# A change to a kernel

A Trainium2 kernel in raw Bass. Each change is traced through the code before it is run; then its result is given, and at the end why.

## The inputs

From the reference program:

~~~python
D_MODEL = 1024
BATCH = 1
SEQ = 512
DEPTH = 1
ATTN_HEADS = 8
ATTN_KV_HEADS = 2
ATTN_HEAD_DIM = 64
Q_PER_KV = ATTN_HEADS // ATTN_KV_HEADS
WINDOW = 128
ATTN_BLOCK = WINDOW
ATTN_WIDTH = ATTN_HEADS * ATTN_HEAD_DIM
KV_WIDTH = ATTN_KV_HEADS * ATTN_HEAD_DIM
HGRN_HEADS = 4
HGRN_KEY_DIM = 128
HGRN_VAL_DIM = 128
HGRN_WIDTH = HGRN_HEADS * HGRN_VAL_DIM
HGRN_KEY_WIDTH = HGRN_HEADS * HGRN_KEY_DIM
HGRN_CHUNK = 32
MIX_WIDTH = ATTN_WIDTH + HGRN_WIDTH
IN_SPLITS = [ATTN_WIDTH, KV_WIDTH, KV_WIDTH, HGRN_KEY_WIDTH, HGRN_KEY_WIDTH, HGRN_WIDTH, HGRN_WIDTH]
IN_WIDTH = sum(IN_SPLITS)
N_GROUPS = 4
EXPERTS_PER_GROUP = 8
N_EXPERTS = N_GROUPS * EXPERTS_PER_GROUP
TOP_K = 2
EXPERT_FF = D_MODEL // 4
NORM_EPS = 1e-6
NEG_INF = -1e30
CTX_LEN = 256
GRID_W = 64
SGU_WIDTH = 1024
SGU_GROUPS = 8
SGU_GROUP_DIM = SGU_WIDTH // SGU_GROUPS
CHUNK = 128
TINY_DIM = 64
ATTN_BLOCK_2 = 128
ROPE_BASE = 10000.0
NA_HEADS = 16
NA_HEAD_DIM = 32
NA_WIDTH = NA_HEADS * NA_HEAD_DIM
def setup_inputs(seed=0):
    out = dict(first_inputs(seed))
    for name, value in second_inputs(seed + 1).items():
        if name != "x":
            out[name + "_2"] = value
    return out
def setup_inputs(seed=0):
    import zlib
    import numpy as np
    out = dict(_drawn_inputs(seed))
    spreads = {}
    factors = {'ln1_pre': 2.955,
     'ln1_post': 3.207,
     'ln2_post': 13.303,
     'attn_out_norm': 3.31,
     'hgrn_lb': 8.0,
     'hgrn_out_norm': 3.701,
     'b_router_group': 8.0,
     'b_router_expert': 3.698,
     'b_in_2': 15.474,
     'sgu_ln_b_2': 82.647,
     'na_rpb_2': 29.793,
     'attn_sinks': 8.0,
     'ctx_2': 25.84,
     'b_ada_2': 3.023,
     'sgu_ln_g_2': 9.554,
     'sgu_b_s_2': 9.303,
     'c_ctx_2': 6.795,
     'tiny_w_o_2': 3.37,
     'b_router_2': 3.001}
    for name, (base, spread) in spreads.items():
        noise = np.random.default_rng([zlib.crc32(name.encode()), seed]).standard_normal(out[name].shape)
        drawn = base * np.exp(spread * noise) if base else spread * noise
        out[name] = __import__('jax').numpy.asarray(drawn.astype(out[name].dtype))
    for name, factor in factors.items():
        out[name] = (out[name] * factor).astype(out[name].dtype)
    return out
~~~

## The kernel

This version passes the check below. Parts that the changes do not touch are left out, as marked.

~~~python
import concourse.bass as bass
from concourse import mybir
from contextlib import ExitStack
F32 = mybir.dt.float32
F32R = mybir.dt.float32r
BF16 = mybir.dt.bfloat16
I32 = mybir.dt.int32
U32 = mybir.dt.uint32
ALU = mybir.AluOpType
ACT = mybir.ActivationFunctionType
AXX = mybir.AxisListType.X
EPS = 1e-6
# ... lines 13 to 26 left out
        self.make, self.counting, self.sems, self.stages = make, True, {}, []
    def sem(self, name):
        if self.counting:
            return None
        if name not in self.sems:
            self.sems[name] = self.make(name)
        return self.sems[name]
class Stage:
    def __init__(self, book, name):
        self.book, self.name, self.at, self.count = book, name, {}, {}
        book.stages.append(self)
    def up(self, who, *key, by=1):
        self.count[who] = self.count.get(who, 0) + by
        if self.book.counting:
            assert key not in self.at, (self.name, key)
            self.at[key] = (who, self.count[who])
        assert self.at[key] == (who, self.count[who])
        return self.book.sem(f"{self.name}_{who}"), by
    def to(self, *key):
        if self.book.counting:
            return None, 0
        who, value = self.at[key]
        return self.book.sem(f"{self.name}_{who}"), value
# ... lines 50 to 52 left out
    def wait_ge(self, sem, value):
        if sem is not None and self.seen.get(id(sem), 0) < value:
            self.eng.wait_ge(sem, value)
            self.seen[id(sem)] = value
class Slot:
    def __init__(self, ring, at, ap, free, name):
        self.ring, self.at, self.ap, self.free, self.name = ring, at, ap, free, name
    def up(self):
        return self.ring.stage.up(f"slot{self.ring.lane.get(self.at, self.at)}", *self.name, by=16)
    @property
    def landed(self):
        return self.ring.stage.to(*self.name)
class Ring:
    def __init__(self, book, name, bufs):
        self.book, self.bufs, self.stage, self.table, self.lane = book, list(bufs), Stage(book, name), {}, {}
        self.reset()
    def reset(self):
        self.until = [[] for _ in self.bufs]
        self.order = list(range(len(self.bufs)))
    def turn(self, stage, key, out, order=None):
        order = self.order if order is None else order
        at = order.pop(0)
        order.append(at)
        free = [st.to(*key) for st, key in self.until[at]]
        self.until[at] = [(stage, out)]
        self.table[(stage.name, key)] = at
        return Slot(self, at, self.bufs[at], free, (stage.name,) + key)
    def of(self, stage, *key):
        at = self.table.get((stage.name, key), 0) if self.book.counting else self.table[(stage.name, key)]
        return Slot(self, at, self.bufs[at], None, (stage.name,) + key)
def cut(ap, k):
    return ap.rearrange("p (a b) -> p a b", a=k)
def bc(ap, shape):
    return ap.broadcast_to(shape)
def build(nc, a, out):
    ctx = ExitStack()
    with ctx:
        book = Book(lambda name: ctx.enter_context(nc.semaphore(name)))
        ARENA = 53000
        A_AT = (nc.sbuf_base + 63) // 64 * 64
        A = nc.alloc_sbuf_tensor_at("arena", [128, ARENA], F32, offset=A_AT)
        psum = [ctx.enter_context(nc.psum_tensor(f"ps{i}", [128, 512], F32))[:, :] for i in range(8)]
        banks = Ring(book, "bank", psum)
        top = [0]
        def mem(n, at=None):
            if at is None:
                at = top[0]
                top[0] += n
            assert at + n <= ARENA
            return A[:, at:at + n]
        def tensor_at(name, n, dt, word):
            return nc.alloc_sbuf_tensor_at(name, [128, n], dt, offset=A_AT + 4 * word)[:, :]
        def dram(name, shape):
            return nc.dram_tensor(name, shape, F32, kind="Internal").ap()
        NS = 6
        slots = [mem(2048) for _ in range(NS)]
        X_AT = top[0]
        X = mem(4096)
        HT_AT = top[0]
        HT = mem(4096)
        ACC_AT = top[0]
        ACC = mem(4096)
        SCR_AT = top[0]
        SCR = mem(4096)
# ... lines 117 to 121 left out
        ident = mem(128)
# ... lines 123 to 152 left out
        LOW = top[0] = (top[0] + 15) // 16 * 16
# ... lines 154 to 160 left out
        MORE1 = [HT_AT, HT_AT + 2048, SCR_AT, ACC_AT, ACC_AT + 2048]
# ... lines 162 to 168 stand in the diff
                     tensor_at(f"wl{tag}{q}", 1024, F32R, at + 2048 * q + 1024)) for q in range(2)]
        def pair_tiles(tag, hi_at, lo_at):
            return [[tensor_at(f"{tag}{n}{k}", 512, F32R, o + 512 * k) for k in range(8)]
                    for n, o in (("hi", hi_at), ("lo", lo_at))]
        HP1 = pair_tiles("h1", HT_AT, ACC_AT)
        W1S = halves("a", SCR_AT)
# ... lines 175 to 179 left out
        at = LOW
# ... lines 181 to 185 left out
        def stage(name):
            return Stage(book, name)
# ... lines 188 to 190 left out
        def pe_mm(pe, pairs, o, start=True, stop=True, check=False):
            for i, (l, r) in enumerate(pairs):
                z = pe.matmul(o, l, r, start=start and i == 0, stop=stop and i == len(pairs) - 1, skip_group_check=check)
            return z
# ... lines 195 to 207 left out
        def pe_turn(pe, w, st, tag, k, srcs, out, nt=4, order=None):
# ... lines 209 to 214 left out
        def sp_weight(sp, w, st, i, src, n, out, order=None):
            s = ring.turn(st, ("w", i), out, order)
            for f in s.free:
                w.wait_ge(*f)
            sp.dma_start(s.ap[:, 0:n], src).then_inc(*s.up())
        def act_hi(act, w, st, i, q, W, n, need=()):
# ... lines 221 to 228 left out
        def dve_lo(dve, w, st, i, q, W, n):
# ... lines 230 to 232 left out
            hi, lo = (v[:, 0:n // 2] for v in W[q])
            dve.tensor_tensor(lo, s.ap[:, q * (n // 2):(q + 1) * (n // 2)], hi.bitcast(F32), ALU.subtract).then_inc(
                *st.up("dve", "lo", i, q))
        def three(st, mv):
            (sh, sl), (mh, ml) = st, mv
            return [(sh, mh), (sh, ml), (sl, mh)]
        def pe_feat(pe, w, st, i, q, js, W, H, n=2048, order=None):
            wh, wl = (cut(v[:, 0:n // 2], 4) for v in W[q])
            w.wait_ge(*st.to("lo", i, q))
            for j in js:
# ... lines 243 to 247 left out
                pairs = []
# ... lines 249 to 252 left out
        def pe_tokm(pe, w, st, i, q, c0, c1, W, H, bias=None, n=2048, order=None, between=None, need=None):
            wh, wl = (cut(v[:, 0:n // 2], 4) for v in W[q])
# ... lines 255 to 293 left out
        ADA = [(a["ada1"], MOD1, bada1, 1), (a["ada2"], MOD2, bada2, 2)]
# ... lines 295 to 307 left out
        def sp_ada(sp, w, n, order=None):
# ... lines 309 to 346 left out
        def dve_ada(dve, w, n):
            layer, sec, half = PAIRS[n]
            _, MOD, bias, width = ADA[layer]
# ... lines 350 to 357 left out
        def dve_spread(dve, w, st, tag, layer, sec, G, need=()):
            dve_diag(dve, w, st, tag, layer, sec, G, need)
            dve_spread_rows(dve, w, st, tag, G)
        def dve_diag(dve, w, st, tag, layer, sec, G, need=()):
            _, MOD, _, width = ADA[layer]
# ... lines 363 to 374 left out
        def pe_spread(pe, w, st, tag, G, order=None):
# ... lines 376 to 413 left out
        def act_norm_split(act, w, st, G, S, H, ks):
            w.wait_ge(*st.to("G", ks[0] // 4))
            for k in ks:
                if k % 2 == 0:
# ... lines 418 to 420 left out
                    act.activation(split_full(k), banks.of(st, "n", "T", k).ap, ACT.Identity, bias=S[:, k:k + 1],
                                   scale=G[:, k:k + 1]).then_inc(*st.up("act", "full", k))
                w.wait_ge(*st.to("full", k))
                act.activation(H[0][k], split_full(k), ACT.Copy).then_inc(*st.up("act", "hhi", k))
        def dve_scale_cols(dve, w, st, key, layer, sec, j, g, dst):
            _, MOD, _, width = ADA[layer]
            w.wait_ge(*ada.to(*mod_of(layer, sec)))
# ... lines 428 to 434 stand in the diff
            dve.memset(ones_b, 1.0).then_inc(*cst.up("dve", "bf", 0))
            dve.tensor_copy(ltri_b, ltri).then_inc(*cst.up("dve", "bf", 1))
            for v in range(2):
                dve.tensor_scalar(cut(iotaD[:, 128 * v:128 * v + 128], 2), bc(iota128[:, 64 * v:64 * v + 64].unsqueeze(1), [128, 2, 64]),
                                  1.0, None, ALU.add).then_inc(*cst.up("dve", "slots", v))
            for t in range(4):
                dve.memset(TOKC[:, t, 1:2], 256.0 * t - 1024.0).then_inc(*cst.up("dve", "tile", t))
                dve.tensor_scalar(TOKC[:, t, 0:1], p, 2.0, None, ALU.mult).then_inc(*cst.up("dve", "tok", t))
            dve.tensor_scalar(KHC[:, 1:2], p, 64.0, -1.0, ALU.is_ge, ALU.mult).then_inc(*cst.up("dve", "h", 0))
# ... lines 444 to 452 left out
        V = cut(take(512), 4)
# ... lines 454 to 458 left out
        PT = cut(slots[5], 16)
        LBR = take(1024)
        KD = cut(take(2048), 4)
# ... lines 462 to 468 stand in the diff
            for i, (dst, src) in enumerate(((ALB, a["alibi"]), (LBR[:, 0:512], row("attn_norm")),
                                            (LBR[:, 512:1024], row("hgrn_norm")))):
                pool.dma_start(dst, src).then_inc(*ld.up("alb", "alb", i, by=16))
        def dve_floor(dve, w):
# ... lines 473 to 475 left out
            dve.tensor_tensor(e0, lb2[:, 0:4], lbm, ALU.subtract).then_inc(*w1.up("dve", "e0"))
            dve.tensor_tensor(e1, lb2[:, 4:8], lbm, ALU.subtract).then_inc(*w1.up("dve", "e1"))
# ... lines 478 to 496 left out
        at1, hg, wo = stage("at"), stage("hg"), stage("wo")
# ... lines 498 to 1023 left out
        n2 = stage("n2")
        RB, TB1, MB1 = [0, 1, 2, 3], [4, 5], [6]
        def pe_rows_tile(pe, w, st, lhs, t):
            for half in range(2):
                b = banks.turn(st, ("r", t, half), ("y", t, half), RB)
                for f in b.free:
                    w.wait_ge(*f)
                for i in (2 * half, 2 * half + 1):
                    s = ring.of(st, "w", i)
                    w.wait_ge(*s.landed)
                    wv = cut(s.ap, 8)
                    z = pe_mm(pe, [(lhs[:, k, t * 128:(t + 1) * 128], wv[:, k, :]) for k in range(8)],
                              b.ap[:, i % 2 * 256:(i % 2 + 1) * 256])
                z.then_inc(*st.up("pe", "r", t, half))
        def pe_tile_turn(pe, w, st, t, xn, nt=4):
# ... lines 1039 to 1057 left out
        def pe_tile_major(pe, w, st, t, halves=range(2)):
# ... lines 1059 to 1120 left out
        def act_tile_major(act, w, st, t, H, halves=range(2)):
# ... lines 1122 to 1203 left out
        at = LOW + 1024
# ... lines 1205 to 1297 left out
        def act_router1(act, w):
# ... lines 1299 to 1301 left out
            w.wait_ge(*n2.to("ez"))
# ... lines 1303 to 1308 stand in the diff
        YBALL = take(512 * NY)
        YB = [YBALL[:, 512 * i:512 * i + 512] for i in range(NY)]
# ... lines 1311 to 1317 stand in the diff
        LTMP, LPL, LROW = take(8), take(2), take(2).bitcast(I32)
        DSP = take(1024)
        at = (at + 15) // 16 * 16
# ... lines 1321 to 1323 left out
        WREST = [take(256) for _ in range(2)]
# ... lines 1325 to 1328 left out
        assert at <= ARENA
        class Experts:
            def __init__(self, tag, E, V, K, S, mask, maskr, weights, H, gu, dn, Y):
                self.tag, self.E, self.V, self.K, self.S = tag, E, V, K, S
# ... lines 1333 to 1341 stand in the diff
                    v = DSP[:, used[0]:used[0] + n]
# ... lines 1343 to 1347 left out
                self.oe, self.sta, self.pad, self.base, self.b1, self.pairs = (tk(1) for _ in range(6))
                self.tab, self.tabB, self.nov = tk(128).bitcast(I32), tk(128), tk(1).bitcast(I32)
                self.RW = RWT[:, 0:24 * E].rearrange("p (t e j) -> p t e j", t=4, j=6)
# ... lines 1351 to 1357 stand in the diff
                    self.lpb = [tensor_at(f"lpb{j}", 512, BF16, X_AT + 3584 + 256 * j) for j in range(2)]
# ... lines 1359 to 1492 left out
        def dve_rows(dve, w, x, q):
# ... lines 1494 to 1498 left out
            dve.tensor_scalar(s1, GI[:, 2 * q:2 * q + 2], float(x.K), x.KH, ALU.mult, ALU.add).then_inc(*st.up("dve", "s1", q))
            w.wait_ge(*st.to("s1", q))
            dve.tensor_tensor(SI[:, 2 * q:2 * q + 2], s1, v[:, :, 2], ALU.add).then_inc(*st.up("dve", "si", q))
# ... lines 1502 to 1513 stand in the diff
            pool.indirect_dma_start(x.Y, bass.IndirectOffsetOnAxis(ap=SI[:, u:u + 1], axis=0), YB[u % NY], None,
                                    bounds_check=1024 * x.K - 1, oob_is_err=False).then_inc(
                *x.st.up(f"yo{u % NY}", "yo", u, by=16))
        def pe_xrows(pe, w, x, e):
            for v in range(x.V):
                u = x.V * e + v
                b = banks.turn(x.st, ("xt", u), ("xe", u), BX)
                for f in b.free:
# ... lines 1522 to 1538 stand in the diff
                if i < 2:
                    s = ring.turn(x.st, ("gu", e, i), ("g", e, 0) if x.V == 1 and i == 0 else ("g", e))
# ... lines 1541 to 1557 left out
                flags[e] = pe.value_load(x.big[0:1, e:e + 1], min_val=0, max_val=1)
        def pe_gate(pe, w, x, e):
# ... lines 1560 to 1566 stand in the diff
            for f in b.free:
                w.wait_ge(*f)
            w.wait_ge(*s0.landed)
            w.wait_ge(*st.to("xe", x.V * e))
            if x.V == 1:
                pe_gate_part(pe, b.ap, X[:, 0:512], wk, range(4), 0).then_inc(*st.up("pe", "g", e, 0))
                w.wait_ge(*s1.landed)
                pe_gate_part(pe, b.ap, X[:, 0:512], wk, range(4, 8), 0).then_inc(*st.up("pe", "g", e))
                return
            w.wait_ge(*s1.landed)
            w.wait_ge(*st.to("xe", 2 * e + 1))
            with pe.If(flags[e] > 0):
# ... lines 1579 to 1585 stand in the diff
            return pv[:, :, 0, :], pv[:, :, 1, :], cut(H, 2)
        def act_gate(act, w, x, e):
            g, _, hv = gate_views(x, e)
            w.wait_ge(*x.st.to("g", e))
            if e >= 2:
                w.wait_ge(*x.st.to("ht", e - 2))
            act.activation(hv, g, ACT.Silu).then_inc(*x.st.up("act", "silu", e))
        def dve_gate(dve, w, x, e):
            _, u, hv = gate_views(x, e)
            w.wait_ge(*x.st.to("silu", e))
            dve.tensor_tensor(hv, hv, u, ALU.mult).then_inc(*x.st.up("dve", "h", e))
        def pe_hidden(pe, w, x, e):
            b = banks.turn(x.st, ("ht", e), ("hte", e), [5])
            for f in b.free:
# ... lines 1600 to 1613 stand in the diff
                    z = pe.matmul(b[64 * h:64 * h + 64, :], T[:, s * 128 + 64 * j:s * 128 + 64 * j + 64],
                                  wv[:, j, h * 512:h * 512 + 512], start=j == 0, stop=j == 1, tile_position=(0, 64 * h))
            return z
# ... lines 1617 to 1623 stand in the diff
                    w.wait_ge(*f)
            w.wait_ge(*s.landed)
            w.wait_ge(*st.to("hte", e))
            if x.V == 2:
                with pe.If(flags.pop(e) > 0):
                    pe_down_part(pe, bs[1].ap, T, wv, 1)
            pe_down_part(pe, bs[0].ap, T, wv, 0).then_inc(*st.up("pe", "d", e))
# ... lines 1631 to 1742 left out
                    dve_ctx(dve, w, e)
# ... lines 1744 to 1753 stand in the diff
                    for v in range(x.V):
                        pool_gather(pool, w, x, x.V * (e + ahead) + v)
# ... lines 1756 to 1759 left out
        def sp_experts(sp, w, x, lo, hi):
            for e in range(lo, hi):
                sp_expert(sp, w, x, e)
        class Further:
# ... lines 1764 to 1770 stand in the diff
        LXT, LG0, LG1, LNI, LHT, LD = range(6)
# ... lines 1772 to 1806 left out
        def further_fetch(pool, x, n):
            return pool.indirect_dma_start(x.lxg[n], None, x.H, bass.IndirectOffsetOnAxis(ap=LIX[n][0], axis=0),
                                           bounds_check=1023, oob_is_err=False)
# ... lines 1810 to 1813 left out
        def last_user(x, ring_length, n):
            return max(u for u in range(x.V * x.E) if u % ring_length == n)
# ... lines 1816 to 1853 left out
        def pool_further_fetches(pool, w, x, L):
# ... lines 1855 to 1861 stand in the diff
                for n in range(2):
                    further_fetch(pool, x, n).then_inc(L.sem(f"xg{n}"), 16)
        def dve_further(dve, w, x, L):
            w.wait_ge(*x.st.to("d", x.S - 1))
            if book.counting:
                return
            n = turns(dve, x)
            sp_, sa, sv = L.sem("pe"), L.sem("act"), L.sem("dve")
# ... lines 1870 to 1945 left out
        def pool_further(pool, w, x, L):
# ... lines 1947 to 1951 left out
            if not book.counting:
                for j in range(2):
                    pool.indirect_dma_start(x.lyb[j], None, x.H, bass.IndirectOffsetOnAxis(ap=GI[:, 0:1], axis=0),
                                            bounds_check=1023, oob_is_err=False).then_inc(L.sem(f"yo{j}"), 16)
# ... lines 1956 to 1961 left out
                            pool.sem_inc(L.sem("mark"), 1)
                            further_fetch(pool, x, j).then_inc(L.sem(f"xg{j}"), 16)
                            pool.wait_ge(sv, v_at(i, j, LY))
                            pool.sem_inc(L.sem("mark"), 1)
# ... lines 1966 to 1969 left out
                    pool.sem_inc(L.sem("mark"), 1)
# ... lines 1971 to 2010 left out
                        sp.sem_inc(L.sem("mark"), 1)
# ... lines 2012 to 2081 left out
        xa = Experts("a", 32, 1, 2, 32, m1v, M1, w1v, H1, a["egu1"], a["ed1"], Y1)
# ... lines 2083 to 2086 left out
        def sp_more(x, at, until):
            ring.order.insert(at[0], at[1])
            ring.until[at[1]] = until
        CTXJ, CTXS = [13, 14, 4, 11, 12], [4, 5, NS + 7, NS + 8, NS + 7]
        def sp_ctx(sp, w, c):
# ... lines 2092 to 2094 left out
                w.wait_ge(*f)
# ... lines 2096 to 2108 stand in the diff
                    ring.order.remove(CX)
# ... lines 2110 to 2150 left out
        at = LOW
# ... lines 2152 to 2155 left out
        HC_AT = at
# ... lines 2157 to 2159 left out
        TT_AT = at
# ... lines 2161 to 2165 left out
        BIN_AT = at
# ... lines 2167 to 2180 left out
        NQ = cut(ACC[:, 0:2048], 4)
# ... lines 2182 to 2239 left out
        def act_l2(act, w):
# ... lines 2241 to 2279 left out
            for i in (11, 12):
                for j in range(2):
                    c = (2 * (i - 9) + j) % 4
                    w.wait_ge(*w2.to(*(("ctx", i) if j else ("ctx0", i))))
                    act.activation(NKC[:, c, :], banks.of(w2, "ck", i, j).ap[:, 0:256], ACT.Identity,
                                   bias=binc[:, 8 + 2 * (i - 9) + j:9 + 2 * (i - 9) + j]).then_inc(*w2.up("act", "ckout", i, j))
# ... lines 2286 to 2349 left out
        w2 = stage("w2")
# ... lines 2351 to 2357 left out
        def sp_w2(sp, w):
            ring.order[:] = [0, 1]
            for i in range(23):
                sp_weight(sp, w, w2, i, SRC2[i], width2(i), ("lo", i, 1))
                if i == 0:
                    sp_ctx(sp, w, 4)
                if i >= 15:
                    name, src, n = ("a", a["wupa"], 2048) if i < 19 else ("b", a["wupb"], 1024)
                    c = (i - 15) % 4
                    s = ring.turn(w2, ("up", name, c), ("up", name, c, 1))
# ... lines 2368 to 2373 stand in the diff
        def dve_lo2(dve, w, i):
            for q in range(2):
                dve_lo(dve, w, w2, i, q, W2S, width2(i))
        def pe_w2_feat(pe, w, i):
            for q in range(2):
                pe_feat(pe, w, w2, i, q, (0, 1), W2S, HP2).then_inc(*w2.up("pe", "mm", i, q))
        def pe_w2_tokm(pe, w, i, m, bias, need=None, order=None):
            for q in range(2):
                pe_tokm(pe, w, w2, i, q, 0, m, W2S, HP2, bias, width2(i), order, need=need).then_inc(*w2.up("pe", "mm", i, q))
# ... lines 2383 to 2392 left out
        def pe_ctx_tokm(pe, w, i):
            wv = ctx_weights(w, i)
# ... lines 2395 to 2398 left out
        def pe_ctx_feat(pe, w, i, js=range(2)):
            wv = ctx_weights(w, i)
# ... lines 2401 to 2404 left out
        def pe_ctx_tiny(pe, w):
            wv = ctx_weights(w, 4)
# ... lines 2407 to 2419 left out
        def act_v(act, w):
            for i in range(5):
                act_hi2(act, w, i + 1)
                if i < 4:
                    w.wait_ge(*w2.to("mm", i, 1))
# ... lines 2425 to 2427 left out
        def dve_v(dve, w):
            for i in range(5):
                dve_lo2(dve, w, i + 1)
            w.wait_ge(*w2.to("mm", 4, 1))
            for tp in range(2):
# ... lines 2433 to 2439 stand in the diff
            sn = rope[:, 128:256].rearrange("p (t a i) -> p t a i", t=4, a=2)
# ... lines 2441 to 2444 left out
            for q in range(2):
# ... lines 2446 to 2448 left out
                if q:
                    w.wait_ge(*ro.to("turned", 0, 1))
                dve.tensor_tensor(p1, x1, cs, ALU.mult).then_inc(*ro.up("dve", "x1c", q))
                dve.tensor_tensor(p2, x2, sn, ALU.mult).then_inc(*ro.up("dve", "x2s", q))
                w.wait_ge(*ro.to("x2s", q))
                dve.tensor_tensor(o1, p1, p2, ALU.subtract).then_inc(*ro.up("dve", "turned", q, 0))
                w.wait_ge(*ro.to("turned", q, 0))
                dve.tensor_tensor(p1, x2, cs, ALU.mult).then_inc(*ro.up("dve", "x2c", q))
# ... lines 2457 to 2465 stand in the diff
        def pe_u(pe, w):
            UB[:], TS[:], TT_[:] = [0, 1, 2, 3], [4, 5], [6, 7]
            for i in range(5, 9):
                for q in range(2):
                    for j in range(2):
                        z = pe_feat(pe, w, w2, i, q, (j,), W2S, HP2, order=UB)
                        if j:
                            z.then_inc(*w2.up("pe", "mm", i, q))
# ... lines 2474 to 2713 left out
                dve.tensor_tensor(UT[:, g, :], UT[:, g, :], banks.of(sg, "mm", g).ap, ALU.mult).then_inc(*sg.up("dve", "oa", g))
# ... lines 2715 to 2727 left out
        VB = small[:, 88:92]
# ... lines 2729 to 2755 left out
        def dve_qkv(dve, w):
            w.wait_ge(*sg.to("mm", 7))
            for i in range(9, 15):
# ... lines 2759 to 2761 left out
                if i == 13:
                    w.wait_ge(*w2.to("vb"))
                    dve.tensor_copy(VB, banks.of(w2, "vb").ap[:, 0:4]).then_inc(*w2.up("dve", "vbout"))
        na = stage("na")
        NG = 16
# ... lines 2767 to 2773 stand in the diff
        def queries(rs, c, m, s=0):
            return NQ[rs, c, 128 * m:128 * m + 128] if m < MIXED else NQ[rs, c, 384 + 64 * s:448 + 64 * s]
# ... lines 2776 to 2787 left out
        MA = cut(X, 8)
# ... lines 2789 to 2809 left out
        def pool_na(pool, w):
            nb = a["nabias"].rearrange("h q n -> q h n")
            for n in range(NG):
# ... lines 2813 to 2817 left out
                at_ = 0
# ... lines 2819 to 2921 left out
        def pe_part(pe, w, n):
            b_, j, step = part(n)
            i, js = 15 + b_, slice(j * 128, (j + 1) * 128)
            if step < 2:
                q = step
                wh, wl = (cut(v, 4) for v in W2S[q])
# ... lines 2928 to 2932 left out
                pairs = []
# ... lines 2934 to 2978 left out
        def act_exponent(act, w, n, r):
            P, st = P8[4 * (n % 2) + r], stN[n % 2]
            w.wait_ge(*na.to("low", n, r))
            act.activation(P, P, ACT.Exp, bias=st[0][:, r:r + 1], scale=-1.0, accum_out=st[1][:, r:r + 1]).then_inc(
                *na.up("act", "exp", n, r))
        def act_turned(act, w, n, r):
            w.wait_ge(*na.to("t", n, r))
            if n >= 2:
                w.wait_ge(*na.to("o", n - 2))
            act.activation(PT8[4 * (n % 2) + r], banks.of(na, "t", n, r).ap, ACT.Copy).then_inc(*na.up("act", "pt", n, r))
# ... lines 2989 to 2995 stand in the diff
                if n:
                    act_gate_a(act, w, 2 * n - 1)
                for r in range(4 if n < NG else 0):
# ... lines 2999 to 3032 left out
        def dve_na(dve, w):
            dve.tensor_scalar(HB8, binc[:, 16:24], 0.5, None, ALU.mult).then_inc(*w2.up("dve", "halved"))
            for n in range(NG):
# ... lines 3036 to 3043 left out
                if n:
# ... lines 3045 to 3076 stand in the diff
                    c = 2 * i + j
                    w.wait_ge(*w2.to("mm", 19 + i, 1))
                    if c >= 2:
# ... lines 3080 to 3089 stand in the diff
                    w.wait_ge(*w2.to("up", "b", i, j))
# ... lines 3091 to 3098 stand in the diff
                elif i == 1:
                    dve_diag(dve, w, v2, "gf", 1, 5, GFF)
                elif i == 2:
                    dve_spread_rows(dve, w, v2, "gm", GMX)
# ... lines 3103 to 3122 stand in the diff
                    pe_tile_router(pe, w, n3, wr2, 64, t - 2, ("sc",))
# ... lines 3124 to 3129 left out
        at = LOW + 64
# ... lines 3131 to 3137 left out
        def act_v2(act, w):
            for t in range(4):
                if t:
                    act_tile_cols(act, w, n3, t - 1, G2, S2, h_cols)
                act_tile_norm(act, w, n3, t, v2.to("x", t), x3, acc3)
# ... lines 3143 to 3145 left out
            for t in range(4):
# ... lines 3147 to 3152 stand in the diff
            dve.tensor_copy(S2, m2[:, 24:32, 0]).then_inc(*n3.up("dve", "S"))
            for t in range(4):
                for half in range(2):
                    c = slice(512 * half, 512 * half + 512)
                    w.wait_ge(*v2.to("r", t, half))
                    dve.tensor_tensor(acc3[:, t, c], banks.of(v2, "r", t, half).ap, GMX[:, c], ALU.mult).then_inc(
                        *v2.up("dve", "y", t, half))
                w.wait_ge(*v2.to("y", t, 1))
# ... lines 3161 to 3189 left out
        xb = Experts("b", 64, 2, 8, 56, m2k, M2, w2v, H2, a["egu2"], a["ed2"], Y2)
# ... lines 3191 to 3201 left out
        def pe_sh(pe, w):
# ... lines 3203 to 3205 left out
            for j in range(2):
                for q in range(2):
# ... lines 3208 to 3213 left out
                    wv = cut(ss[q].ap, 8)
# ... lines 3215 to 3308 left out
        def dve_finish(dve, w, t):
# ... lines 3310 to 3321 left out
            for half in range(2):
                c = slice(512 * half, 512 * half + 512)
# ... lines 3324 to 3330 stand in the diff
            pool_experts(pool, w, xb, fb, xb.S, xb.E)
# ... lines 3332 to 3403 left out
        book.counting = False
        for st in book.stages:
# ... lines 3406 to 3410 left out
        def _(eng):
            pe_program(eng)
        @block.scalar
        def _(eng):
            act_program(eng)
        @block.vector
        def _(eng):
            dve_program(eng)
        @block.gpsimd
        def _(eng):
            pool_program(eng)
        @block.sync
        def _(eng):
# ... lines 3424 to 3435 left out
        e, _, n = w.shape
# ... lines 3437 to 3535 left out
~~~

## The check

Each version is built for the chip and then run in the instruction-level simulator with its race detector on. The run must end, and the outputs must be finite and agree with the reference within bounds. A version can fail by a data race, a semaphore race, a deadlock, NaN or inf, wrong values, a read of memory that it has not written, or a refusal by the build. The simulator fills memory that was never written with NaN and refuses most reads of bytes that still belong to an earlier tile. The race detector takes semaphore waits and drains, with what follows from them, as order. Queue order serves between TensorE's matmuls and transposes, except in the row-tile case below; on another engine it does not order a compute instruction's write after an earlier compute instruction's read, whatever the distance. It also counts as data races, when nothing orders them, two engines on one PSUM bank and 32-partition quadrant, reads included; two matmuls from different row tiles of one tiling mode into one bank and quadrant; and two Pool instructions in which different Q7 cores both read or both write the same 16 partitions, the cores being counted from each operand's start partition. A wait on an engine's compute instruction covers its earlier compute instructions. Most reads of SBUF or PSUM bytes last written under another tensor's name are refused, padding included.

## Change 1, to the kernel above

~~~diff
--- before.py
+++ after.py
@@ -162,7 +162,7 @@
         MORE2 = [HT_AT, HT_AT + 2048, SCR_AT]
         LATER = [LOW + 32, LOW + 2080, LOW + 4128, LOW + 14336]
         LAST = SCR_AT + 2048
-        ring = Ring(book, "ring", slots + [A[:, o:o + 2048] for o in MORE1 + LATER + [LAST, LOW + 32, LOW + 3624, LOW + 10792]])
+        ring = Ring(book, "ring", slots + [A[:, o:o + 2048] for o in MORE1 + LATER + [LAST, LOW + 32]])
         ring.lane = {NS + 5: NS, NS + 6: NS + 1, NS + 7: NS + 2, NS + 8: NS + 3}
         def halves(tag, at):
             return [(tensor_at(f"wh{tag}{q}", 1024, F32R, at + 2048 * q),
@@ -428,7 +428,7 @@
             w.wait_ge(*ld.to(*VECS))
             sc = cut(MOD, 48)[:, sec * 8:(sec + 1) * 8, j] if width > 1 else MOD[:, sec * 8:(sec + 1) * 8]
             dve.scalar_tensor_tensor(dst, sc, 1.0, g, ALU.add, ALU.mult).then_inc(*st.up("dve", key))
-        cst = stage("cst")
+        cst = w1 = stage("w1")
         def dve_consts(dve, w):
             w.wait_ge(*ld.to(*ROWS))
             p = eidx[:, 64:65]
@@ -462,7 +462,6 @@
         LG, B3, E3 = (cut(slots[i], 4) for i in (3, 4, 5))
         DC = small[:, 104:168].rearrange("p (h n) -> p h n", h=4)
         lbm, e0, e1, lb, oml = (small[:, 16 + 4 * i:20 + 4 * i] for i in range(5))
-        w1 = stage("w1")
         win1 = a["win1"]
         NJ1 = 11
         def pool_rows1(pool, w):
@@ -1303,6 +1302,7 @@
             act.activation(ez, ez, ACT.Exp).then_inc(*n2.up("act", "e exp"))
         at = LOW + 2600
         XBALL = take(2048)
+        XB = [XBALL[:, 1024 * i:1024 * i + 1024] for i in range(2)]
         HB = [take(256) for _ in range(2)]
         TB = [take(256) for _ in range(2)]
         NY = 6
@@ -1311,7 +1311,6 @@
         NX = 8
         XGALL = take(512 * NX)
         XG = [XGALL[:, 512 * i:512 * i + 512] for i in range(NX)]
-        HTB1 = mem(512, LOW + 2080)
         GI, SI, WS = take(128).bitcast(I32), take(128).bitcast(I32), take(128)
         S0T, S1T = [take(2) for _ in range(2)], [take(2) for _ in range(2)]
         LIX = [(take(1).bitcast(I32), take(1), take(1).bitcast(I32), take(1)) for _ in range(2)]
@@ -1333,9 +1332,6 @@
                 self.F = S if S == E else S - 3
                 self.mask, self.maskr, self.weights, self.H, self.gu, self.dn, self.Y = mask, maskr, weights, H, gu, dn, Y
                 self.NP, self.per = E * V // 2, 2 // V
-                self.NX = NX if V == 2 else NX // 2
-                self.XB = [XBALL[:, 512 * V * i:512 * V * i + 512 * V] for i in range(2)]
-                self.HB, self.TB = (HB, TB) if V == 2 else ([HTB1[:, o + 128 * i:o + 128 * i + 128] for i in range(2)] for o in (0, 256))
                 self.st = stage("x" + tag)
                 used = [0]
                 def tk(n):
@@ -1351,7 +1347,7 @@
                 self.KH = KHC[:, 0:1] if K == 8 else KHC[:, 1:2]
                 if S == E:
                     self.lxg, self.lyb, self.lpb = XG[0:2], YB[2:4], [v[:, 0:512] for v in PBT[0:2]]
-                    self.lxb, self.lhb, self.ltb = ([v[:, 0:n] for v in b] for b, n in ((self.XB, 512), (self.HB, 128), (self.TB, 128)))
+                    self.lxb, self.lhb, self.ltb = ([v[:, 0:n] for v in b] for b, n in ((XB, 512), (HB, 128), (TB, 128)))
                 else:
                     self.lxg, self.lyb, self.lxb = ([X[:, o + 512 * j:o + 512 * j + 512] for j in range(2)] for o in (0, 1024, 2048))
                     self.lhb, self.ltb = ([X[:, o + 128 * j:o + 128 * j + 128] for j in range(2)] for o in (3072, 3328))
@@ -1502,12 +1498,12 @@
             dve.tensor_reduce(WS[:, 2 * q:2 * q + 2], v[:, :, 3:6], AXX, ALU.add).then_inc(*st.up("dve", "ws", q))
         def pool_gather(pool, w, x, u):
             w.wait_ge(*x.st.to("gi", u // 2))
-            if u < x.NX:
+            if u < NX:
                 w.wait_ge(*x.st.to("clear"))
             else:
-                w.wait_ge(*x.st.to("xt", u - x.NX))
-            pool.indirect_dma_start(XG[u % x.NX], None, x.H, bass.IndirectOffsetOnAxis(ap=GI[:, u:u + 1], axis=0),
-                                    bounds_check=1023, oob_is_err=False).then_inc(*x.st.up(f"xg{u % x.NX}", "xg", u, by=16))
+                w.wait_ge(*x.st.to("xt", u - NX))
+            pool.indirect_dma_start(XG[u % NX], None, x.H, bass.IndirectOffsetOnAxis(ap=GI[:, u:u + 1], axis=0),
+                                    bounds_check=1023, oob_is_err=False).then_inc(*x.st.up(f"xg{u % NX}", "xg", u, by=16))
         def pool_scatter(pool, w, x, u):
             w.wait_ge(*x.st.to("y", u))
             w.wait_ge(*x.st.to("si", u // 2))
@@ -1522,17 +1518,17 @@
                     w.wait_ge(*f)
                 w.wait_ge(*x.st.to("xg", u))
                 for c in range(4):
-                    z = pe.transpose(b.ap[:, c * 128:(c + 1) * 128], XG[u % x.NX][:, c * 128:(c + 1) * 128], ident)
+                    z = pe.transpose(b.ap[:, c * 128:(c + 1) * 128], XG[u % NX][:, c * 128:(c + 1) * 128], ident)
                 z.then_inc(*x.st.up("pe", "xt", u))
         def act_xrows(act, w, x, e):
             u = x.V * e
             w.wait_ge(*x.st.to("xt", u))
             if e >= 2:
                 w.wait_ge(*x.st.to("g", e - 2))
-            act.activation(x.XB[e % 2][:, 0:512], banks.of(x.st, "xt", u).ap, ACT.Copy).then_inc(*x.st.up("act", "xe", u))
+            act.activation(XB[e % 2][:, 0:512], banks.of(x.st, "xt", u).ap, ACT.Copy).then_inc(*x.st.up("act", "xe", u))
             if x.V == 2:
                 w.wait_ge(*x.st.to("xt", u + 1))
-                act.activation(x.XB[e % 2][:, 512:1024], banks.of(x.st, "xt", u + 1).ap, ACT.Copy).then_inc(
+                act.activation(XB[e % 2][:, 512:1024], banks.of(x.st, "xt", u + 1).ap, ACT.Copy).then_inc(
                     *x.st.up("act", "xe", u + 1))
         def sp_expert(sp, w, x, e, parts=range(3)):
             for i in parts:
@@ -1560,7 +1556,7 @@
             st = x.st
             s0, s1 = ring.of(st, "gu", e, 0), ring.of(st, "gu", e, 1)
             w0, w1_ = cut(s0.ap, 4), cut(s1.ap, 4)
-            X = x.XB[e % 2]
+            X = XB[e % 2]
             b = banks.turn(st, ("g", e), ("h", e), BG)
             def wk(k):
                 return (w0 if k < 4 else w1_)[:, k % 4, :]
@@ -1579,7 +1575,7 @@
                 pe_gate_part(pe, b.ap, X[:, 512:1024], wk, range(8), 1)
             pe_gate_part(pe, b.ap, X[:, 0:512], wk, range(8), 0).then_inc(*st.up("pe", "g", e))
         def gate_views(x, e):
-            b, H = banks.of(x.st, "g", e).ap, x.HB[e % 2]
+            b, H = banks.of(x.st, "g", e).ap, HB[e % 2]
             if x.V == 1:
                 return b[:, 0:128], b[:, 128:256], H[:, 0:128]
             pv = b.rearrange("p (s g f) -> p s g f", s=2, g=2)
@@ -1600,14 +1596,14 @@
                 w.wait_ge(*f)
             w.wait_ge(*x.st.to("h", e))
             for v in range(x.V):
-                z = pe.transpose(b.ap[:, v * 128:(v + 1) * 128], x.HB[e % 2][:, v * 128:(v + 1) * 128], ident)
+                z = pe.transpose(b.ap[:, v * 128:(v + 1) * 128], HB[e % 2][:, v * 128:(v + 1) * 128], ident)
             z.then_inc(*x.st.up("pe", "ht", e))
         def dve_hidden(dve, w, x, e):
             n = 128 * x.V
             w.wait_ge(*x.st.to("ht", e))
             if e >= 2:
                 w.wait_ge(*x.st.to("d", e - 2))
-            dve.tensor_copy(x.TB[e % 2][:, 0:n], banks.of(x.st, "ht", e).ap[:, 0:n]).then_inc(*x.st.up("dve", "hte", e))
+            dve.tensor_copy(TB[e % 2][:, 0:n], banks.of(x.st, "ht", e).ap[:, 0:n]).then_inc(*x.st.up("dve", "hte", e))
         def pe_down_part(pe, b, T, wv, s):
             for j in range(2):
                 for h in range(2):
@@ -1617,7 +1613,7 @@
         def pe_down(pe, w, x, e):
             st = x.st
             s = ring.of(st, "dn", e)
-            wv, T = cut(s.ap, 2), x.TB[e % 2]
+            wv, T = cut(s.ap, 2), TB[e % 2]
             bs = [banks.turn(st, ("dv", x.V * e + v), ("y", x.V * e + v), BY) for v in range(x.V)]
             for b in bs:
                 for f in b.free:
@@ -1744,10 +1740,10 @@
         def pool_clear(pool, w, x, need):
             for key in need:
                 w.wait_ge(*key)
-            pool.memset(XGALL[:, 0:512 * x.NX], 0.0).then_inc(*x.st.up("pool", "clear"))
+            pool.memset(XGALL, 0.0).then_inc(*x.st.up("pool", "clear"))
         def pool_experts(pool, w, x, L, lo, hi):
-            ahead = x.NX // x.V
-            for u in range(x.NX if lo == 0 else 0):
+            ahead = NX // x.V
+            for u in range(NX if lo == 0 else 0):
                 pool_gather(pool, w, x, u)
             for e in range(lo, hi):
                 if e + ahead < x.E:
@@ -1764,7 +1760,7 @@
             def __init__(self, x):
                 self.x, self.st = x, stage("f" + x.tag)
             def sem(self, name):
-                return book.sem(f"l{self.x.tag}_{name}")
+                return book.sem("mark" if name == "mark" else f"l{self.x.tag}_{name}")
             def slots(self):
                 return [ring.of(self.st, "w", q).ap for q in range(6)]
         KP, KA, KV, PRE, PREV = 6, 2, 11, 13, 1
@@ -1855,7 +1851,7 @@
             w.wait_ge(*L.st.to("gi", 1))
             if x.S == x.E:
                 for n in range(2):
-                    w.wait_ge(*x.st.to("xt", last_user(x, x.NX, n)))
+                    w.wait_ge(*x.st.to("xt", last_user(x, NX, n)))
             else:
                 w.wait_ge(*cb.to("base", 3))
             if not book.counting:
@@ -2096,13 +2092,11 @@
             sp.dma_start(s.ap[:, 0:width2(i)], SRC2[i]).then_inc(*s.up())
         def sp_xa(sp, w):
             for i in (3, 4):
-                sp_more(xa, (i - 3, NS + i), [(w1, ("mm", 10, 1))])
-            for i in (11, 12):
-                sp_more(xa, (i - 7, NS + i), [(wo, ("gated", "T", 3))])
+                sp_more(xa, (NS + i - 3, NS + i), [(w1, ("mm", 10, 1))])
             for i in (0, 1, 2):
-                sp_more(xa, (NS + i + 4, NS + i), [(n2, ("hrows", 3)), (n2, ("tm", 3, 1)), (xa.st, ("xg", 0))])
-            sp_more(xa, (NS + 4, NS + 10), [(n2, ("w", 3))])
-            sp_more(xa, (NS + 8, NS + 9), [(n2, ("hrows", 3)), (n2, ("tm", 3, 1)), (xa.st, ("xg", 0))])
+                sp_more(xa, (NS + i + 2, NS + i), [(n2, ("hrows", 3)), (n2, ("tm", 3, 1)), (xa.st, ("xg", 0))])
+            sp_more(xa, (NS + 2, NS + 10), [(n2, ("w", 3))])
+            sp_more(xa, (NS + 6, NS + 9), [(n2, ("hrows", 3)), (n2, ("tm", 3, 1)), (xa.st, ("xg", 0))])
             for e in range(xa.E):
                 sp_expert(sp, w, xa, e)
                 if e == 5:
@@ -2368,6 +2362,15 @@
                     for f in s.free:
                         w.wait_ge(*f)
                     sp.dma_start(s.ap[:, 0:n], src[c]).then_inc(*s.up())
+                if i == 19:
+                    for c in range(2):
+                        ring.until[NS + 5 + c] = [(w2, ("up", "a", 3, 1))]
+                        sp_out_weight(sp, w, c, ("r", 3, 0), NS + 5 + c)
+        def sp_out_weight(sp, w, i, out_, at_):
+            s = ring.turn(v2, ("w", i), out_, [at_])
+            for f in s.free:
+                w.wait_ge(*f)
+            sp.dma_start(WORAW[i], a["wout2"][i]).then_inc(*s.up())
         def act_hi2(act, w, i):
             for q in range(2):
                 act_hi(act, w, w2, i, q, W2S, width2(i))
@@ -2433,7 +2436,7 @@
                 dve.tensor_copy(TT[:, 2 * tp:2 * tp + 2, :], cut(banks.of(w2, "t", 4, tp).ap[:, 0:384], 2)).then_inc(
                     *w2.up("dve", "tout", 4, tp))
             dve_rope(dve, w)
-        ro = stage("ro")
+        ta = ro = lnst = stage("ta")
         RO = [PBUF[0][:, 0:256], PBUF[0][:, 256:512]]
         def dve_rope(dve, w):
             cs = rope[:, 0:128].rearrange("p (t a i) -> p t a i", t=4, a=2)
@@ -2457,9 +2460,7 @@
                 dve.tensor_tensor(p2, x1, sn, ALU.mult).then_inc(*ro.up("dve", "x1s", q))
                 w.wait_ge(*ro.to("x1s", q))
                 dve.tensor_tensor(o2, p1, p2, ALU.add).then_inc(*ro.up("dve", "turned", q, 1))
-        lnst = stage("ln")
         s1, mu, s2, r2 = (small[:, 4 * i:4 * i + 4] for i in range(4))
-        ta = stage("ta")
         stat = [small[:, 64 + 4 * i:68 + 4 * i] for i in range(3)]
         WST = JUNK
         UB, TS, TT_ = [0, 1, 2, 3], [4, 5], [6, 7]
@@ -2767,7 +2768,7 @@
         NBUF = [SCR[:, 2048:4096], A[:, TT_AT:TT_AT + 2048]]
         P8 = [mem(512, free_at + 512 * i) for i in range(8)]
         PT8 = [mem(512, o + 512 * i) for o in (free_at + 4096, HC_AT) for i in range(4)]
-        OBT = NQ
+        OBH, OBL = ([tensor_at(f"{n}{c}", 512, F32R, o + 512 * c) for c in range(4)] for n, o in (("obh", ACC_AT), ("obl", ACC_AT + 2048)))
         NS_, NT_, NO_, NG_ = [0, 1, 2, 3], [4, 5], [6], [7]
         RS = 32 ** -0.5
         QCOL, MIXED, STRIP = (0, 24, 48), 3, (0, 4, 2)
@@ -2989,7 +2990,11 @@
         def act_values(act, w, c):
             w.wait_ge(*na.to("o", 4 * c + 3))
             w.wait_ge(*w2.to("vbout"))
-            act.activation(OBT[:, c, :], banks.of(na, "o", c).ap, ACT.Identity, bias=VB[:, c:c + 1]).then_inc(*na.up("act", "ob", c))
+            act.activation(OBH[c], banks.of(na, "o", c).ap, ACT.Identity, bias=VB[:, c:c + 1]).then_inc(*na.up("act", "ob hi", c))
+        def dve_values(dve, w, c):
+            w.wait_ge(*na.to("ob hi", c))
+            dve.scalar_tensor_tensor(OBL[c], banks.of(na, "o", c).ap, VB[:, c:c + 1], OBH[c].bitcast(F32), ALU.add,
+                                     ALU.subtract).then_inc(*na.up("dve", "ob", c))
         def act_na(act, w):
             w.wait_ge(*w2.to("ctx", 14))
             for n in range(NG + 1):
@@ -3045,32 +3050,75 @@
                     dve_split_rest(dve, w, 2 * n - 1)
                 else:
                     dve_value_rows(dve, w, (4, 5))
+                if n > 4 and n % 4 == 1:
+                    dve_values(dve, w, n // 4 - 1)
                 dve_scaled(dve, w, n, 0)
                 dve_lowest(dve, w, n, 3)
                 for r in range(1, 4):
                     dve_scaled(dve, w, n, r)
                 dve_split_rest(dve, w, 2 * n)
             dve_gate_a(dve, w, 2 * NG - 1)
-        MT = cut(SCR, 8)
-        SG = [A[:, BIN_AT + 512 * i:BIN_AT + 512 * i + 512] for i in range(2)]
+            dve_values(dve, w, 3)
+        MTHI = cut(tensor_at("mthi", 4096, F32R, SCR_AT), 8)
+        MTLO = cut(tensor_at("mtlo", 4096, F32R, LOW + 11424), 8)
+        UBHI = [cut(tensor_at(f"ubhi{i}", 1024, F32R, o), 4) for i, o in enumerate((TT_AT, LOW + 15520))]
+        UBLO = cut(tensor_at("ublo", 1024, F32R, 0), 4)
+        WO_AT = [LATER[0], LATER[1], 2 * 2048, 3 * 2048]
+        WORAW = [tensor_at(f"woraw{i}", 2048, F32, o) for i, o in enumerate(WO_AT)]
+        WOHI = [tensor_at(f"wohi{i}", 2048, F32R, o) for i, o in enumerate((HC_AT, LOW + 9376, 4 * 2048, 5 * 2048))]
+        WOLO = [tensor_at(f"wolo{i}", 2048, F32R, o) for i, o in enumerate(WO_AT)]
+        SG = [tensor_at(f"gate{i}", 512, F32, BIN_AT + 512 * i) for i in range(2)]
         def pe_gates(pe, w):
             for i in range(4):
                 if i:
                     pe_w2_feat(pe, w, 19 + i)
                 if i == 2:
                     pe_spread(pe, w, v2, "gm", GMX)
-                s = ring.of(w2, "up", "b", i)
-                wb = cut(s.ap[:, 0:1024], 4)
                 for j in range(2):
                     js = slice(j * 128, (j + 1) * 128)
                     b = banks.turn(w2, ("ub", i, j), ("mb", i, j))
                     for f in b.free:
                         w.wait_ge(*f)
-                    w.wait_ge(*s.landed)
+                    w.wait_ge(*w2.to("ub lo", i))
                     w.wait_ge(*na.to("ob", 3))
-                    pe_mm(pe, [(wb[:, k, js], OBT[:, k, :]) for k in range(4)], b.ap).then_inc(*w2.up("pe", "up", "b", i, j))
+                    pairs = []
+                    for k in range(4):
+                        pairs += three((UBHI[i % 2][:, k, js], UBLO[:, k, js]), (OBH[k], OBL[k]))
+                    pe_mm(pe, pairs, b.ap).then_inc(*w2.up("pe", "up", "b", i, j))
+        def act_up_hi(act, w, i):
+            s = ring.of(w2, "up", "b", i)
+            w.wait_ge(*s.landed)
+            w.wait_ge(*na.to("o", NG - 1))
+            if i >= 2:
+                w.wait_ge(*w2.to("up", "b", i - 2, 1))
+            act.activation(UBHI[i % 2], cut(s.ap[:, 0:1024], 4), ACT.Copy).then_inc(*w2.up("act", "ub hi", i))
+        def dve_up_lo(dve, w, i):
+            s = ring.of(w2, "up", "b", i)
+            w.wait_ge(*s.landed)
+            w.wait_ge(*w2.to("ub hi", i))
+            assert book.counting or s.at == 0
+            dve.tensor_tensor(UBLO, cut(s.ap[:, 0:1024], 4), UBHI[i % 2].bitcast(F32), ALU.subtract).then_inc(
+                *w2.up("dve", "ub lo", i))
+        def act_out_hi(act, w, i):
+            s = ring.of(v2, "w", i)
+            w.wait_ge(*s.landed)
+            w.wait_ge(*na.to("o", NG - 1))
+            if i >= 2:
+                w.wait_ge(*w2.to("mm", 22, 1))
+            for q in range(2):
+                c = slice(1024 * q, 1024 * q + 1024)
+                act.activation(WOHI[i][:, c], WORAW[i][:, c], ACT.Copy).then_inc(*v2.up("act", "wo hi", i, q))
+        def dve_out_lo(dve, w, i):
+            s = ring.of(v2, "w", i)
+            w.wait_ge(*s.landed)
+            for q in range(2):
+                c = slice(1024 * q, 1024 * q + 1024)
+                w.wait_ge(*v2.to("wo hi", i, q))
+                dve.tensor_tensor(WOLO[i][:, c], WORAW[i][:, c], WOHI[i][:, c].bitcast(F32), ALU.subtract).then_inc(
+                    *v2.up("dve", "wo lo", i, q))
         def act_gates(act, w):
             for i in range(4):
+                act_up_hi(act, w, i)
                 if i < 3:
                     act_hi2(act, w, 20 + i)
                 for j in range(2):
@@ -3080,10 +3128,22 @@
                         w.wait_ge(*w2.to("mt", c - 2))
                     act.activation(SG[j], banks.of(w2, "f", 19 + i, j).ap, ACT.Sigmoid, bias=binc[:, 24 + c:25 + c]).then_inc(
                         *w2.up("act", "out", 19 + i, j))
+                if i < 2:
+                    act_out_hi(act, w, i)
+                w.wait_ge(*na.to("o", NG - 1))
+                for j in range(2):
+                    c = 2 * i + j
+                    w.wait_ge(*w2.to("merged", c))
+                    act.activation(MTHI[:, c, :], SG[j], ACT.Copy).then_inc(*w2.up("act", "mt hi", c))
+            for i in (2, 3):
+                act_out_hi(act, w, i)
         def dve_gates(dve, w):
             for i in range(4):
+                dve_up_lo(dve, w, i)
                 if i < 3:
                     dve_lo2(dve, w, 20 + i)
+                if i < 2:
+                    dve_out_lo(dve, w, i)
                 for j in range(2):
                     c = 2 * i + j
                     w.wait_ge(*w2.to("out", 19 + i, j))
@@ -3091,8 +3151,13 @@
                     dve.tensor_tensor(SG[j], SG[j], banks.of(w2, "ub", i, j).ap, ALU.mult).then_inc(*w2.up("dve", "mb", i, j))
                     w.wait_ge(*w2.to("mb", i, j))
                     w.wait_ge(*w2.to("ma", i, j))
-                    w.wait_ge(*na.to("o", NG - 1))
-                    dve.scalar_tensor_tensor(MT[:, c, :], MA[:, c, :], 0.5, SG[j], ALU.mult, ALU.add).then_inc(
+                    dve.scalar_tensor_tensor(SG[j], MA[:, c, :], 0.5, SG[j], ALU.mult, ALU.add).then_inc(
+                        *w2.up("dve", "merged", c))
+                w.wait_ge(*na.to("o", NG - 1))
+                for j in range(2):
+                    c = 2 * i + j
+                    w.wait_ge(*w2.to("mt hi", c))
+                    dve.tensor_tensor(MTLO[:, c, :], SG[j], MTHI[:, c, :].bitcast(F32), ALU.subtract).then_inc(
                         *w2.up("dve", "mt", c))
                 if i == 0:
                     dve_diag(dve, w, v2, "gm", 1, 2, GMX)
@@ -3103,20 +3168,35 @@
         v2, n3 = stage("v2"), stage("n3")
         GMX, GFF = MSA, GA
         def sp_v2(sp, w):
+            for i in (2, 3):
+                ring.until[i] = [(w2, ("mm", 22, 1))]
+                sp_out_weight(sp, w, i, ("r", 3, 1), i)
             for i in (2, 3, 4, 5):
                 ring.order.append(i)
-                ring.until[i] = [(w2, ("mm", 22, 1))]
-            for i in range(4):
-                sp_weight(sp, w, v2, i, a["wout2"][i], 2048, ("r", 3, i // 2))
+                ring.until[i] = [(v2, ("r", 3, 1))]
             w.wait_ge(*w2.to("mt", 7))
             for t in range(4):
                 sp.dma_start(x3[:, t, :], XR[t * 128:(t + 1) * 128, :]).then_inc(*ld.up(f"x{t}", "xr", t, by=16))
+        def pe_out_tile(pe, w, t):
+            ts = slice(t * 128, (t + 1) * 128)
+            for half in range(2):
+                b = banks.turn(v2, ("r", t, half), ("y", t, half), RB)
+                for f in b.free:
+                    w.wait_ge(*f)
+                for i in (2 * half, 2 * half + 1):
+                    w.wait_ge(*v2.to("wo lo", i, 1))
+                for k in range(8):
+                    w.wait_ge(*w2.to("mt", k))
+                    for i in (2 * half, 2 * half + 1):
+                        wh, wl = cut(WOHI[i], 8), cut(WOLO[i], 8)
+                        z = pe_mm(pe, three((MTHI[:, k, ts], MTLO[:, k, ts]), (wh[:, k, :], wl[:, k, :])),
+                                  b.ap[:, i % 2 * 256:(i % 2 + 1) * 256], k == 0 and i % 2 == 0, k == 7, True)
+                z.then_inc(*v2.up("pe", "r", t, half))
         def pe_v2(pe, w):
             pe_spread(pe, w, v2, "gf", GFF)
-            w.wait_ge(*w2.to("mt", 7))
             RB[:], TB1[:], MB1[:] = [0, 1, 2, 3], [4, 5], [6, 0]
             for t in range(4):
-                pe_rows_tile(pe, w, v2, MT, t)
+                pe_out_tile(pe, w, t)
                 if t:
                     pe_tile_turn(pe, w, n3, t - 1, acc3)
                 if t >= 2:
@@ -3147,6 +3227,8 @@
                 act_tile_major(act, w, n3, t, H2)
         def dve_v2(dve, w):
             dve_spread_rows(dve, w, v2, "gf", GFF)
+            for i in (2, 3):
+                dve_out_lo(dve, w, i)
             w.wait_ge(*v2.to("gm", "G", 1))
             w.wait_ge(*w2.to("up", "b", 3, 1))
             dve_scale_cols(dve, w, n3, "G", 1, 4, 0, nffn, G2)
@@ -3324,7 +3406,7 @@
                 dve.scalar_tensor_tensor(x3[:, t, c], x3[:, t, c], r, FN[:, c], ALU.mult, ALU.mult).then_inc(
                     *cb.up("dve", "out", *((t,) if half else ("first",))))
         def pool_xb(pool, w):
-            pool_clear(pool, w, xb, [w2.to("mt", 7)])
+            pool_clear(pool, w, xb, [v2.to("r", 3, 1)])
             w.wait_ge(*n3.to("hrows", 3))
             pool_experts(pool, w, xb, fb, 0, xb.S)
             pool_further(pool, w, xb, fb)
~~~

### Trace

1. Hunks, in the diff's order.
- The ring loses entries 17 and 18 (`LOW + 3624`, `LOW + 10792`).
- `cst` and `w1` become one stage; the later `w1` goes.
- `XB` becomes global, `HTB1` goes, and `x.NX`, `x.XB`, `x.HB`, `x.TB` become globals.
- The `mark` semaphore is shared by both `Further` objects.
- `sp_xa` drops the two extra slots and moves its insert positions.
- `sp_w2` loads `wout2` parts 0 and 1 at i == 19; `sp_out_weight` is new.
- `ta`, `ro`, `lnst` become one stage.
- `OBT` becomes `OBH`/`OBL`; `dve_values` is new.
- `MT`, the up-b weights and the output weights get F32R high/low pairs.
- `sp_v2`, `pe_out_tile` and `dve_v2` follow; `pool_clear` for xb waits on `("r", 3, 1)`.

2. Ring indices: slots 0..5, `MORE1` 6..10, `LATER` 11..14, `LAST` 15, `LOW + 32` 16. Does a user of 17 or 18 remain? The only printed one was `sp_more(xa, (i - 7, NS + i), ...)` for 11 and 12, which goes. `NS + 10` is 16 and still exists. From six slots, the inserts put 9 and 10 at positions 6 and 7, then 6, 7, 8 at 8..10, then 16 at 8 and 15 at 12. Every named entry is in range.

3. Gathers. `XGALL` starts at LOW+2600+2048+512+512+3072 = LOW+8744 and ends at LOW+12840. Dropped entry 18 was LOW+10792..12840, its second half, so eight buffers for xa no longer meet a weight slot. Dropped entry 17 began at LOW+3624, the second half of `XBALL`. The first trip gathers u = 0..7 after `clear`; u = 8 waits on `("xt", 0)`; u = 31 uses buffer 7 and waits on `("xt", 23)`. Closed.

4. Merged stages. `Stage.up` asserts unique keys and the same count in both passes, and each semaphore is named by its incrementer, so `w1_dve` and `ta_dve` remain one-engine counters. Some keys are in omitted lines; no printed pair collides. `mark` is incremented by Pool and SP and no printed line waits on it.

5. Output weights 0 and 1. `ring.until[NS + 5 + c] = [(w2, ("up", "a", 3, 1))]` names entries 11 and 12, LOW+32..4128. `CTXS` uses 4, 1, 13, 14, so no context weight is there. The preceding holder is in omitted lines; the wait covers PE up to the last up-a matmul. At i = 19 SP waits for this before loading i = 20; PE's up-a needs only slots already loaded. No cycle appears. Lanes 6 and 7 are shared with old entries whose counts came earlier.

6. In-place low parts: does `WOLO[i]` destroy raw data too soon? ACT writes `("wo hi", i, q)` for half q; DVE waits for it, reads that half of `WORAW` and overwrites the same half. The other half stays under the `woraw` name for its own read. The low half is read by PE only after `w.wait_ge(*v2.to("wo lo", i, 1))`. Closed.

7. Up-b weights. `ring.order[:] = [0, 1]`: weights 0..14 alternate and 14 takes slot 0; 15 takes 1, up-a 0 takes 0, and so on; 19 takes 1, up-b 0 takes 0. Thus up-b is at slot 0 for i = 0..3, as `assert book.counting or s.at == 0` wants. `UBLO` at word 0 overwrites it after ACT's copy. The next DMA waits on `("up", "b", i, 1)`. `UBHI[0]` is rewritten at i = 2 after `("up", "b", 0, 1)`.

8. Could the gates deadlock? i = 0: ACT copies up-b, converts weight 20, makes two sigmoids, copies wout 0. DVE does `UBLO`, lows of 20, wout low 0, then products. PE needs `ub lo` and `("ob", 3)`, both before the products. ACT then waits on `merged` 0 and 1, made without a later ACT step; DVE then waits on `mt hi`. i = 1: sigmoids wait on `mt` 0 and 1, done. i = 3: no weight conversion and no wout until after the loop; `act_out_hi` 2 and 3 wait on `mm 22 1`, PE work already issued. It advances.

9. Attention values. `OBH[c]` sits on the old `NQ[:, c]` and is written after `("o", 4c+3)`. DVE makes `OBL[0]`, `[1]`, `[2]` at n = 5, 9, 13 and `[3]` at the end. The key `("ob", c)` moves to DVE and follows `("ob hi", c)`, so a bank wait on it covers both readers. The operands are one PSUM tensor, a [P,1] scalar and one SBUF tensor, which is legal. Could PE at o(4) wait for `ob` 0 while DVE at n = 5 waits for PE? ACT's call position, PE's order and the earlier user of ACC's second half are in omitted lines. PE's scores for n = 5 are needed by DVE before the values, so PE has to issue them before o(4). No printed line closes a cycle.

10. Memory of the pairs. `WOHI[1]` is LOW+9376..11424, `MTLO` LOW+11424..15520, `UBHI[1]` LOW+15520..16544. ACT waits on `("o", NG - 1)` before `UBHI`, `WOHI` and `MTHI`; DVE waits on it before `MTLO`. `XGALL` overlaps `WOHI[1]` and `MTLO`, and `pool_clear` now waits on `v2.to("r", 3, 1)`, the last reader. `GI`, `SI`, `WS` and `DSP` from LOW+12840 also overlap `MTLO`; `dve_rows` belongs to the expert phase. Omitted lines hold the first `DSP` write for xb and the tensors at `at = LOW + 64`, which would share bytes with `WOLO[0]` if written early. This stays open.

11. Weights 2 and 3. SP waits on `mm 22 1` for slots 2 and 3; `WOHI[2]`, `WOHI[3]` lie on slots 4 and 5 and ACT waits on the same. `ring.until` for 2..5 becomes `(v2, ("r", 3, 1))`, so xb loads wait for the last read. Slots 0 and 1 do not hold output weights now.

12. PSUM in `pe_out_tile`. For half 0, i = 0 at k = 0 starts and clears the bank's bits; i = 1 at k = 0 has no start, finds its columns clear and overwrites, as the Trainium skill's PSUM page states. k = 1..7 add. Columns 0..255 and 256..511 are disjoint. No later start clears the bank inside a group. The waits on `mt k` also cover `mt hi`, because DVE waited on it. Both operands are F32R, written by ACT or DVE under the names PE reads.

13. Forecast. No certain fault follows from the printed lines. The riskiest new access is xb's clear of `XGALL` over `MTLO` and `WOHI[1]`, closed by `v2.to("r", 3, 1)`. The remaining risk is a race of early routing or norm tensors with `MTLO` or `WOLO[0]`, then a wait cycle around `("ob", c)`. A pass is more likely.

Verdict before the run: it passes the check (chance of passing: 70 in 100).

### Result

The version passed the check. It also gave the right result on a Trainium2 chip.

## Why change 1 passed

A near version read memory that it had not written, or went out of bounds:

~~~text
RuntimeError: Attempt to read data for sbuf tensor woraw0_100 (id: 57) accessed memory that's potentially conflicting with
  - arena_49 (line 93, 
~~~

From that version to this one:

~~~diff
--- before.py
+++ after.py
@@ -2366,5 +2366,10 @@
                     for c in range(2):
                         ring.until[NS + 5 + c] = [(w2, ("up", "a", 3, 1))]
-                        sp_weight(sp, w, v2, c, a["wout2"][c], 2048, ("r", 3, 0), [NS + 5 + c])
+                        sp_out_weight(sp, w, c, ("r", 3, 0), NS + 5 + c)
+        def sp_out_weight(sp, w, i, out_, at_):
+            s = ring.turn(v2, ("w", i), out_, [at_])
+            for f in s.free:
+                w.wait_ge(*f)
+            sp.dma_start(WORAW[i], a["wout2"][i]).then_inc(*s.up())
         def act_hi2(act, w, i):
             for q in range(2):
@@ -3166,5 +3171,5 @@
             for i in (2, 3):
                 ring.until[i] = [(w2, ("mm", 22, 1))]
-                sp_weight(sp, w, v2, i, a["wout2"][i], 2048, ("r", 3, 1), [i])
+                sp_out_weight(sp, w, i, ("r", 3, 1), i)
             for i in (2, 3, 4, 5):
                 ring.order.append(i)
~~~

The weak place is the raw output weights, whose bytes carry several names, among them the ring's `arena` slices, `WORAW[i]` and `WOLO[i]`. `WO_AT` is `[LATER[0], LATER[1], 2 * 2048, 3 * 2048]`, the addresses of ring entries 11, 12, 2 and 3. `act_out_hi` and `dve_out_lo` read `WORAW[i]`, so the load must write that tensor. `sp_out_weight` does: it takes the ring turn for its waits and semaphore, then issues `sp.dma_start(WORAW[i], a["wout2"][i])`.

The near version called `sp_weight`, which writes `s.ap[:, 0:n]`, a slice of `arena`. Address, length and waits were the same; only the name differed. Its message refuses a read of `woraw0` in conflict with `arena`. The reader is likely the ACT copy in `act_out_hi`; the message does not name the instruction. The rule comes from the check's statement that most reads of bytes last written under another tensor's name are refused, and the message shows it.

The low part lands on the raw bytes too. Each half waits for `("wo hi", i, q)`, is read as `WORAW` by the subtraction, and only then becomes `WOLO`; the other half keeps its name until its own turn. PE waits for `("wo lo", i, 1)`. The near version on a chip: not run.

The trace in hindsight. Step 6 came nearest to the deciding point: it followed both halves of `WORAW` through ACT and DVE and noted that the second half "stays under the `woraw` name". It never quoted the load that gives the bytes that name, `sp.dma_start(WORAW[i], a["wout2"][i])`; step 12 claimed names only for the matmul operands.

The sums hold: `XGALL` is LOW+8744..12840, and buffer 7 serves u = 31 after `("xt", 23)`.

Steps 4, 5, 9 and 10 leaned on left-out lines. The pass settles for the simulator the doubts on a cycle around `("ob", c)` and on early writes over `MTLO` or `WOLO[0]`.

To carry over. When a ring slot's bytes are read through a separately named tensor at the same address, check that the load itself writes through that name, as well as that its address, length and waits match.
